# A change to a kernel

A Trainium2 kernel in raw Bass. Each change is traced through the code before it is run; then its result is given, and at the end why.

## The inputs

From the reference program:

~~~python
D_MODEL = 1024
BATCH = 1
SEQ = 512
DEPTH = 2
RET_HEADS = 4
RET_DK = 128
RET_DV = 128
FOX_HEADS = 8
FOX_DH = 64
D_FF = 2816
CHUNK = 128
Q_BLOCK = 128
ROPE_BASE = 10000.0
EPS = 1e-6
RET_QK = RET_HEADS * RET_DK
RET_V = RET_HEADS * RET_DV
FOX_W = FOX_HEADS * FOX_DH
IN_SPLITS = (RET_QK, RET_QK, RET_V, RET_V, FOX_W, FOX_W, FOX_W, FOX_HEADS, D_MODEL, D_MODEL)
IN_COLS = sum(IN_SPLITS)
BLOCK = 128
NORM_EPS = 1e-6
SWA_WINDOW = 128
SWA_HEADS = 4
SWA_KV_HEADS = 2
SWA_HEAD_DIM = 64
CONV_WIDTH = 256
CONV_K = 3
MLA_HEADS = 4
MLA_Q_RANK = 256
MLA_KV_RANK = 128
MLA_NOPE_DIM = 64
MLA_ROPE_DIM = 32
MLA_V_DIM = 64
ROPE_THETA = 10000.0
SB_HEADS = 4
SB_HEAD_DIM = 64
GROUP_WIDTH = 256
N_GROUPS = 4
D_MIX = GROUP_WIDTH * N_GROUPS
A_Q = SWA_HEADS * SWA_HEAD_DIM
A_KV = SWA_KV_HEADS * SWA_HEAD_DIM
SB_W = SB_HEADS * SB_HEAD_DIM
D_IN = int(sum(IN_SIZES))
SPLIT_IDX = [int(v) for v in np.cumsum(IN_SIZES)[:-1]]
_drawn_inputs = setup_inputs
def setup_inputs(seed=0):
    out = dict(first_inputs(seed))
    for name, value in second_inputs(seed + 1).items():
        if name != "x":
            out[name + "_2"] = value
    return out
def setup_inputs(seed=0):
    import zlib
    import numpy as np
    out = dict(_drawn_inputs(seed))
    spreads = {}
    factors = {'ret_norm': 3.362,
     'norm_ffn2': 2.733,
     'attn_sinks_2': 8.0,
     'conv_b_2': 8.0,
     'mla_q_norm_2': 5.922,
     'mla_kv_norm_2': 3.596}
    for name, (base, spread) in spreads.items():
        noise = np.random.default_rng([zlib.crc32(name.encode()), seed]).standard_normal(out[name].shape)
        drawn = base * np.exp(spread * noise) if base else spread * noise
        out[name] = __import__('jax').numpy.asarray(drawn.astype(out[name].dtype))
    for name, factor in factors.items():
        out[name] = (out[name] * factor).astype(out[name].dtype)
    return out
~~~

## The kernel

This version passes the check below. Parts that the changes do not touch are left out, as marked.

~~~python
from contextlib import ExitStack
import numpy as np
import concourse.bass as bass
import concourse.mybir as mybir
F32 = mybir.dt.float32
F32R = mybir.dt.float32r
I32 = mybir.dt.int32
BF16 = mybir.dt.bfloat16
ALU = mybir.AluOpType
ACT = mybir.ActivationFunctionType
AX_X = mybir.AxisListType.X
P = 128
D, S, DEPTH, F = 1024, 512, 2, 2816
KD = D // P
TT = S // P
KF = F // P
RH, RDK = 4, 128
FH, FDH = 8, 64
FF_LOW = 32
# ... lines 20 to 24 left out
SWH, SDH = 4, 64
BH, BDH = 4, 64
# ... lines 27 to 32 left out
NEG = -1e31
# ... lines 34 to 71 left out
V_CW = V_KVN + DEPTH
V_CB = V_CW + DEPTH * 6
# ... lines 74 to 83 stand in the diff
        self.four, self.more = four, more
    def __add__(self, panels):
# ... lines 86 to 98 left out
class Steps:
    def __init__(self, sem, *names, started=0):
        self.sem, self.names, self.n, self.started = sem, names, len(names), started
    def at(self, round_, name):
# ... lines 103 to 109 stand in the diff
            return stack.enter_context(nc.sbuf_tensor(name, shape, dt))
        def gap(name, size, stack=ctx):
            sb("gap_" + name, [P, size // 4], F32, stack)
        def sem(name):
            return ctx.enter_context(nc.semaphore(name))
        bank = [ctx.enter_context(nc.psum_tensor(f"bank{i}", [P, S], F32)) for i in range(8)]
# ... lines 116 to 132 left out
        cst = sb("cst", [P, N_CONST])
# ... lines 134 to 137 left out
        root = sb("root", [P, 1])
        start_a = sb("start_a", [P, 1])
# ... lines 140 to 147 stand in the diff
        uh = sb("uh", [P, KF, S], F32R, ffn)
        ul = sb("ul", [P, KF, S], F32R, ffn)
        ta = sb("ta", [P, S], F32, ffn)
        tb = sb("tb", [P, S], F32, ffn)
        sa = sb("sa", [P, S], F32, ffn)
        u32 = sb("u32", [P, S], F32, ffn)
        posi = sb("posi", [P, S], I32, ffn)
# ... lines 155 to 160 stand in the diff
        x2 = sb("x2", [P, KD, S], F32, last_ffn)
        last_ffn.close()
        mix = ExitStack()
# ... lines 164 to 169 left out
        heads = ExitStack()
# ... lines 171 to 231 left out
        qkv_mem = ExitStack()
# ... lines 233 to 264 left out
        msw = sb("msw", [P, S], F32, lat_mem)
        krs = sb("krs", [P, S], F32, lat_mem)
# ... lines 267 to 274 stand in the diff
        sinv = sb("sinv", [P, 2, TT], F32, qkv_mem)
        esk = sb("esk", [P, 2, TT], F32, qkv_mem)
        gsum = sb("gsum", [P, 4, TT], F32, qkv_mem)
        swa_mem = ExitStack()
# ... lines 279 to 281 left out
        swa_mem.close()
        gates = sb("gates", [P, KD, S], F32, qkv_mem)
        xt = sb("xt", [P, 2 * TT, S], F32, qkv_mem)
# ... lines 285 to 298 left out
        out_mem.close()
        hyb.close()
        raw_in = [sem(f"raw_in{i}") for i in range(RAW_SLOTS)]
        split_hi, split_lo = sem("split_hi_act"), sem("split_lo_dve")
# ... lines 303 to 308 stand in the diff
        stored = sem("stored")
        half_tile = sem("half_tile_dve")
# ... lines 311 to 319 left out
        fin_sd = Steps(sem("final_act"), "S2")
        fin_r = Steps(sem("final_dve"), "R1", "A", "B", "R2")
# ... lines 322 to 326 left out
        fin = Steps(sem("ffn_in_dve"), "A", "B", "U", "UL")
# ... lines 328 to 330 left out
        ffs = Steps(sem("forget_dve"), "H", "L", "Z", "ZB", "LF", "C", "CH", "CL0", "CL1")
        ffs_pe = Steps(sem("forget_pe"), "FF")
        ffs_act = Steps(sem("forget_act"), "ABS", "EXP", "LN")
        rg = Steps(sem("rg_dve"), "T", started=1)
        rg_act = Steps(sem("rg_act"), "S", started=1)
        ret_sc, ret_pv, ret_tr = (Steps(sem(f"ret_{k}_pe"), "P") for k in ("scores", "values", "turned"))
        ret = Steps(sem("ret_dve"), "Q", "QC", "QS", "QR", "K", "KC", "KS", "KR", "G0", "P0", "P1", "P2", "P3", "G1")
        ret_end = Steps(ret.sem, "Q", "QC", "QS", "QR", "K", "KC", "KS", "KR", "P0", "P1", "P2", "P3", "G0", "G1")
        ret_n = Steps(sem("ret_norm_dve"), "RC", "N0", "N1", "N2", "N3")
        ret_y = Steps(sem("ret_out_dve"), "Y", "YL")
        ret_sw = Steps(sem("ret_swap_act"), "Q0", "Q1", "K0", "K1")
        ret_sq = Steps(sem("ret_norm_act"), "S0", "S1", "S2", "S3", "SD")
        ret_h = Steps(sem("ret_out_act"), "YH")
        fx_set = sem("fox_set_dve")
        fx_s, fx_v = ([Steps(sem(f"fox_{k}_{e}_pe"), "P") for e in "ab"] for k in ("scores", "values"))
        fx_t = [Steps(sem(f"fox_turned_{e}_pe"), "T0", "T1", "T2") for e in "ab"]
        fx_y = Steps(sem("fox_out_pe"), "TR")
        fx_q = Steps(sem("fox_qk_dve"), "Q", "K")
# ... lines 349 to 356 left out
        mrg_d = Steps(sem("merge_dve"), "G", "R", "F", "M", "L")
        mrg_a = Steps(sem("merge_act"), "SR", "SF", "MH")
        trig = Steps(sem("trig_dve"), "F", "A", *[f"{w}{i}" for w in "sc" for i in range(7)])
# ... lines 360 to 362 left out
        lat = Steps(sem("latent_dve"), "SUM", "I", "GQ", "GK", "N0", "N1", "L0", "NK", "L1", "LK")
        lat_act = Steps(sem("latent_act"), "S0", "S1", "SK", "DQ", "DK", "H0", "H1", "HK")
# ... lines 365 to 369 left out
        conv = Steps(sem("conv_dve"), "C", "X", "U", "A", "B", "D", "G", "Y")
# ... lines 371 to 376 left out
        swa_hi = Steps(sem("swa_operands_act"), "K", "Q0", "Q1")
        swa_lo = Steps(sem("swa_operands_dve"), "K", "Q0", "Q1")
        stick_hi = Steps(sem("stick_operands_act"), "Q0", "K0", "Q1", "K1")
        stick_lo = Steps(sem("stick_operands_dve"), "Q0", "K0", "Q1", "K1")
        swa_sc = Steps(sem("swa_scores_pe"), "SC")
        swa_mx = Steps(sem("swa_max_dve"), "M", "S", "N")
        swa_ex = Steps(sem("swa_exp_act"), "X", "K")
        swa_pe = Steps(sem("swa_values_pe"), "T0", "T1", "V")
        swa_dve = Steps(sem("swa_values_dve"), "E", "Q", "R", "O")
# ... lines 386 to 392 stand in the diff
        gn_pe = Steps(sem("group_pe"), "COL", "T0", "T1", "T2", "BC")
        gn = Steps(sem("group_dve"), "SUM", "I0", "C", "N0", "N1", "I1", "N2", "DG", "B0", "B1")
        gn_act = Steps(sem("group_act"), "S1", "Q0", "Q1", "S0", "D0", "S2", "D1")
# ... lines 396 to 398 left out
        gate_h = Steps(sem("gated_hi_act"), "H")
        gate_l = Steps(sem("gated_lo_dve"), "L")
        sqrt_set = sem("sqrt_set_act")
        x_tr = Steps(sem("x_turned_pe"), "T")
# ... lines 403 to 405 left out
        out_sq = Steps(sem("out_squares_act"), "H", "Q0", "Q1", "Q2", "Q3")
# ... lines 407 to 410 left out
        next_h = Steps(sem("next_dve"), "RC", "H")
        next_tr = Steps(sem("next_turned_pe"), "T")
        next_hi = Steps(sem("next_hi_act"), "A", "B")
        next_lo = Steps(sem("next_lo_dve"), "A", "B")
# ... lines 415 to 420 left out
        STICK_AT = (0, 512, 1024, 896)
# ... lines 422 to 424 left out
        PIECES = ((0, 0, 512), (1, 512, 512), (2, 1024, 256))
# ... lines 426 to 437 left out
        def _(sp):
            sp.dma_start(raw[:, 0, :], stream[0]).then_inc(raw_in[0], 16)
            sp.dma_start(vecs[:], vec).then_inc(vec_in, 16)
            sp.dma_start(raw[:, 1, :], stream[1]).then_inc(raw_in[1], 16)
            for i in range(X_PARTS // 2, X_PARTS):
# ... lines 443 to 448 stand in the diff
                    sp.wait_ge(split_lo, g * RAW_SLOTS + (n + 1 - RAW_SLOTS))
                    sp.dma_start(raw[:, n, :], stream[g * RAW_SLOTS + n]).then_inc(raw_in[n], 16)
            for t in range(TT - 1):
                sp.wait_ge(*post.at((DEPTH - 1) * TT + t, "X"))
                sp.dma_start(out[t], x[:, 2 * t:2 * t + 2, :]).then_inc(stored, 16)
            sp.wait_ge(half_tile, 1)
            sp.dma_start(out[TT - 1, :, 0], x[:, KD - 2, :]).then_inc(stored, 16)
            sp.wait_ge(*post.at(DEPTH * TT - 1, "X"))
            sp.dma_start(out[TT - 1, :, 1], x[:, KD - 1, :]).then_inc(stored, 16)
            sp.wait_ge(stored, 16 * (TT + 1))
        @block.tensor
        def _(pe):
# ... lines 461 to 631 left out
            def forgetting(l, idx):
# ... lines 633 to 659 left out
                        fox_scores(it + 1, 0)
                col_panel(bank[0][:], idx)
# ... lines 662 to 668 stand in the diff
                    pair(t2, False, False)
                pair(pairs - 1, False, True)
            def transposes(p_, sem_):
                for b, blocks in ((6, (6, 7, 8, 9)), (7, (0, 3, 4, 5)), (5, (1, 2))):
                    for j, blk in enumerate(blocks):
                        last = pe.transpose(bank[b][:, j * P:(j + 1) * P], p_[:, blk * P:(blk + 1) * P], ident)
                    last.then_inc(sem_, 1)
            def merge(l, idx):
                banks = ((0, 3, 4), (1, 6, 7))
# ... lines 678 to 703 left out
            def mix_out(l, n, idx):
                for d in range(KD):
# ... lines 706 to 708 left out
                    for k in range(KD):
                        if d == 0:
                            pe.wait_ge(*mrg_d.at(l * KD + k, "L"))
# ... lines 712 to 733 left out
            def split_product(o, q, k, rows, q_cols, k_cols, start):
                (qh, ql), (kh, kl) = q, k
                pe.matmul(o, qh[rows, q_cols], kh[rows, k_cols], start=start, stop=False)
                pe.matmul(o, qh[rows, q_cols], kl[rows, k_cols], start=False, stop=False)
                return pe.matmul(o, ql[rows, q_cols], kh[rows, k_cols], start=False, stop=True)
            def swa_scores(m, h):
                pe.wait_ge(*swa_lo.at(m, f"Q{h % 2}"))
                rows = slice(SDH * (h // 2), SDH * (h // 2 + 1))
                q = aqh[:, h % 2, :], aql[:, h % 2, :]
                for tiles in (0, 2), (1, 3):
# ... lines 744 to 750 stand in the diff
                        c = 2 * P * (qt % 2)
                        k0 = max(qt - 1, 0) * P
                        n = (qt + 1) * P - k0
                        last = split_product(o[:, c + 2 * P - n:c + 2 * P], q, (akh, akl), rows,
                                             slice(qt * P, (qt + 1) * P), slice(k0, k0 + n), False)
                last.then_inc(swa_sc.sem, 1)
            def swa_turn(m, h):
                for b, blocks in ((6, (4, 5, 6, 7)), (7, (1, 2, 3))):
                    for j, blk in enumerate(blocks):
                        last = pe.transpose(bank[b][:, j * P:(j + 1) * P], pr[:, h % 2, blk * P:(blk + 1) * P], ident)
# ... lines 761 to 773 left out
            def stick_scores(m, h):
                pe.wait_ge(*stick_lo.at(m, f"K{h // 2}"))
                rows = slice(BDH * (h % 2), BDH * (h % 2 + 1))
                for j in range(TT):
                    b, c = STICK[j]
                    n = S - j * P
                    last = split_product(bank[STICK_BANKS[h % 2][b]][:, c:c + n], (dkh[:, h // 2, :], dkl[:, h // 2, :]),
                                         (dqh[:, h // 2, :], dql[:, h // 2, :]), rows, slice(j * P, (j + 1) * P),
# ... lines 782 to 799 stand in the diff
                for qt in range(TT):
                    for j in range(qt + 1):
                        at = STICK_AT[j] + (qt - j) * P
                        last = pe.matmul(bank[6][:, qt * BDH:(qt + 1) * BDH], lsg[:, h % 2, at:at + P],
                                         vtm[:, j, 2 * SDH + h * BDH:2 * SDH + (h + 1) * BDH],
                                         start=j == 0, stop=j == qt)
                last.then_inc(sb_pe.sem, 1)
# ... lines 807 to 815 left out
            def hybrid(m):
# ... lines 817 to 879 left out
                for i in range(MH // 2):
                    pe.wait_ge(*pj.at(m, f"A{i}"))
# ... lines 882 to 903 left out
                for h in range(MH):
# ... lines 905 to 909 left out
                    transposes(pr[:, h % 2, :], mla_pe.sem)
# ... lines 911 to 915 left out
                for h in range(SWH):
# ... lines 917 to 924 left out
                    else:
                        if m == 0:
                            pe.wait_ge(*x_tok.at(2 * TT - 1, "E"))
                        stick_scores(m, 0)
# ... lines 929 to 932 left out
                for h in range(BH):
                    it = m * BH + h
                    if h == 0:
# ... lines 936 to 945 stand in the diff
                    else:
                        pe.wait_ge(*gn.at(m, "SUM"))
                        pe.wait_ge(*sb_dve.at(m * BH + 2, "T"))
                        for t in range(TT):
                            last = pe.matmul(bank[4][:, t:t + 1], cgs[:, t * P:(t + 1) * P], ones[:, 0:1],
# ... lines 951 to 956 stand in the diff
                def turn(y, i):
# ... lines 958 to 963 left out
                pe.wait_ge(*sb_dve.at(m * BH + BH - 1, "T"))
# ... lines 965 to 976 left out
                for j, k in enumerate(READY):
# ... lines 978 to 980 left out
                    pe.wait_ge(*gate_l.at(m * KD + j, "L"))
# ... lines 982 to 991 left out
                def turn_next(t):
                    pe.wait_ge(*next_h.at(t, "H"))
# ... lines 994 to 1015 left out
                for t, tiles, turned in ((0, first, None), (1, first, None), (0, rest, 2), (1, rest, None),
                                         (2, first, 3), (2, rest, None), (3, first, None), (3, rest, None)):
                    pe.wait_ge(*next_lo.at(t, "AB"[tiles is rest]))
# ... lines 1019 to 1067 left out
        def _(act):
# ... lines 1069 to 1160 left out
            def fox_turned(it, e, first):
# ... lines 1162 to 1166 left out
                act.activation(fpt[:, e, P:3 * P], bank[5][:, 0:2 * P], ACT.Copy).then_inc(fx_c[e].sem, 1)
            def fox_out(it, t2, b):
                act.wait_ge(*fx_y.at(it, "TR"))
                act.activation(yfh[:, t2, :], bank[b][:], ACT.Copy).then_inc(fx_h.sem, 1)
# ... lines 1171 to 1199 left out
            def merge(l, idx):
                def tile(d, gate_at, out_at):
# ... lines 1202 to 1209 left out
                    act.activation(mh[:, d, :], mg[:], ACT.Copy).then_inc(mrg_a.sem, 1)
# ... lines 1211 to 1238 left out
            def stick_logs(m, h):
                it = m * BH + h
                buf = lsg[:, h % 2, :]
                act.wait_ge(*sb_sc.at(it, "Z"))
                for b, c, n in PIECES:
                    last = act.activation(buf[:, c:c + n], bank[STICK_BANKS[h % 2][b]][:, 0:n], ACT.Abs)
                last.then_inc(sb_ln.sem, 1)
                act.wait_ge(*sb_ln.at(it, "AB"))
# ... lines 1247 to 1252 stand in the diff
                    for i in range(tile, tile + tiles):
                        if q0.more + i + LEAD < N_PANELS:
# ... lines 1255 to 1273 left out
                for i, (name, dst) in enumerate((("N0", cqh[:, 0, :]), ("N1", cqh[:, 1, :]), ("NK", ckh[:]))):
                    act.wait_ge(*lat.at(m, name))
                    act.activation(dst, cn[:, i % 2, :], ACT.Copy).then_inc(lat_act.sem, 1)
# ... lines 1277 to 1279 left out
                for h in range(MH):
                    b = bank[4 + h]
                    act.activation(mq[0:M_NOPE, h, :], b[0:M_NOPE, :], ACT.Copy).then_inc(mla_act.sem, 1)
                    if h:
                        act.wait_ge(*mla.at(m, f"S{h - 1}"))
                    act.activation(msw[64:80, :], b[96:112, :], ACT.Copy).then_inc(mla_act.sem, 1)
                    act.activation(msw[96:112, :], b[64:80, :], ACT.Copy).then_inc(mla_act.sem, 1)
                ahead(BT_DQ, 3)
                act.wait_ge(*nope_pe.at(m, "N"))
                for h in range(MH):
                    own = slice(h % 2 * M_NOPE, (h % 2 + 1) * M_NOPE)
                    act.activation(mk[0:M_NOPE, h, :], bank[2 + h // 2][own, :], ACT.Copy).then_inc(kv_act.sem, 1)
                act.wait_ge(*kv.at(m, "KS"))
                act.wait_ge(*mla.at(m, f"S{MH - 1}"))
                act.activation(kx[64:112, :], krs[0:KR_W, :], ACT.Copy).then_inc(kv_act.sem, 1)
                act.activation(msw[64:80, :], krs[32:48, :], ACT.Copy).then_inc(kv_act.sem, 1)
                act.activation(msw[96:112, :], krs[0:16, :], ACT.Copy).then_inc(kv_act.sem, 1)
                act.wait_ge(*kv.at(m, "KR"))
                for h in range(1, MH):
                    act.activation(mk[64:112, h, :], mk[64:112, 0, :], ACT.Copy).then_inc(kv_act.sem, 1)
# ... lines 1300 to 1304 left out
                def rounded(st, dst, src):
                    act.activation(dst, src, ACT.Copy).then_inc(st.sem, 1)
                ahead(BT_DK, 2)
                mla_probs(m, 0)
                for h in range(MH):
# ... lines 1310 to 1325 left out
                    act.activation(prt[:, 6 * P:10 * P], bank[6][:], ACT.Copy).then_inc(mla_ev.sem, 1)
                    act.wait_ge(*mla_pe.at(it, "T2"))
                    act.activation(prt[:, P:3 * P], bank[5][:, 0:2 * P], ACT.Copy).then_inc(mla_ev.sem, 1)
# ... lines 1329 to 1332 left out
                def x_turned(batch):
                    if m or batch is None:
                        return
                    act.wait_ge(*x_tr.at(batch, "T"))
# ... lines 1337 to 1339 left out
                for h in range(SWH):
# ... lines 1341 to 1346 left out
                    act.activation(prt[:, 4 * P:8 * P], bank[6][:], ACT.Copy).then_inc(swa_ev.sem, 1)
# ... lines 1348 to 1356 left out
                        rounded(stick_hi, dkh[:, 1, :], dk[:, 1, :])
                    elif h == 2:
# ... lines 1359 to 1366 stand in the diff
                        if h:
                            act.wait_ge(*sb_pe.at(it - 1, "V"))
                        stick_logs(m, h + 1)
# ... lines 1370 to 1375 stand in the diff
                        act.wait_ge(*gn_act.at(m, "S1"))
                        group_squares(y_swa, 0)
                    if h == BH - 1:
                        act.wait_ge(*gn_act.at(m, "S0"))
                        act.activation(gstd[:, 0:2, :], gsum[:, 0:2, :], ACT.Sqrt, bias=eps[:], scale=1.0 / GROUP)\
                           .then_inc(gn_act.sem, 1)
                    act.wait_ge(*sb_pe.at(it, "V"))
                    act.activation(y_sb[:, :, h * BDH:(h + 1) * BDH],
                                   bank[6][:, 0:TT * BDH].rearrange("p (t c) -> p t c", c=BDH),
                                   ACT.Copy).then_inc(sb_act.sem, 1)
                act.wait_ge(*sb_act.at(m * BH + BH - 1, "O"))
                group_squares(y_sb, 2)
                act.wait_ge(*gn_act.at(m, "S2"))
# ... lines 1389 to 1391 left out
                def gate_hi(j):
                    act.wait_ge(*gate_y.at(m * KD + j, "Y"))
                    act.activation(ygh[:, READY[j], :], yg[:, j % 2, :], ACT.Copy).then_inc(gate_h.sem, 1)
# ... lines 1395 to 1407 left out
                act.dma_start(g_post[:], rows[2 * m]).then_inc(rows_in, 16)
                if m < DEPTH - 1:
                    act.dma_start(g_next[:], rows[2 * m + 1]).then_inc(rows_in, 16)
# ... lines 1411 to 1417 left out
                def out_std(t):
                    if t < TT - 1:
                        act.wait_ge(*out_pe.at(m, f"T{t}"))
# ... lines 1421 to 1437 left out
                def next_high(t):
                    act.wait_ge(*next_tr.at(t, "T"))
# ... lines 1440 to 1526 left out
        def _(dve):
# ... lines 1528 to 1762 left out
            def merge(l, idx):
                def tile(d, q, gate_at, out_at):
# ... lines 1765 to 1775 left out
                    dve.tensor_tensor(mg[:], mr[:], mf[:], ALU.add).then_inc(mrg_d.sem, 1)
# ... lines 1777 to 1791 left out
            def reduced(w, dst, shift, ready):
# ... lines 1793 to 1799 left out
                dve.tensor_scalar(k, a, 1 / full, shift, ALU.mult, ALU.add).then_inc(trig.sem, 1)
                dve.wait_ge(*trig.at(0, w + "0"))
                dve.tensor_scalar(k, k, 12582912.0, 12582912.0, ALU.add, ALU.subtract).then_inc(trig.sem, 1)
# ... lines 1803 to 1809 left out
                dve.tensor_scalar(dst, dst, shift * full, limit, ALU.add, ALU.min).then_inc(trig.sem, 1)
# ... lines 1811 to 1837 left out
                                  sinv[:, h % 2, :].rearrange("p (t c) -> p t c", c=1).to_broadcast([P, TT, SDH]),
                                  ALU.mult).then_inc(st.sem, 1)
# ... lines 1840 to 1859 stand in the diff
                    for i in range(tile, tile + tiles):
                        if q0.more + i + LEAD < N_PANELS:
# ... lines 1862 to 1888 left out
                dve.wait_ge(*lat_act.at(m, "S1"))
                dve.tensor_tensor(qsq[:, 0, :], qsq[:, 0, :], qsq[:, 1, :], ALU.add).then_inc(lat.sem, 1)
# ... lines 1891 to 1901 left out
                def latent(i):
                    src, g, b = ((cq[:, 0, :], m * 2 + V_QN, 5), (cq[:, 1, :], m * 2 + (V_QN + 1), 5),
                                 (ckv[:], m + V_KVN, 6))[i]
                    if i == 2:
                        dve.wait_ge(*lat.at(m, "L0"))
                    dve.scalar_tensor_tensor(out=cn[:, i % 2, :], in0=src, scalar=vecs[:, bass.ds(g, 1)],
                                             in1=bank[b][:], op0=ALU.mult, op1=ALU.mult).then_inc(lat.sem, 1)
                def latent_lo(i):
                    high, low = ((cqh[:, 0, :], cql[:, 0, :]), (cqh[:, 1, :], cql[:, 1, :]), (ckh[:], ckl[:]))[i]
                    dve.wait_ge(*lat_act.at(m, ("H0", "H1", "HK")[i]))
                    dve.tensor_tensor(low, cn[:, i % 2, :], high.bitcast(F32), ALU.subtract).then_inc(lat.sem, 1)
# ... lines 1913 to 1931 left out
                for h in range(MH):
# ... lines 1933 to 1938 left out
                    dve.tensor_tensor(mq[R, h, :], t1[R, :], t2[R, :], ALU.add).then_inc(mla.sem, 1)
# ... lines 1940 to 1960 left out
                def conv_step(c):
# ... lines 1962 to 1971 left out
                    elif j == 1:
# ... lines 1973 to 1980 left out
                        for k, name in ((1, "A"), (2, "B")):
                            dve.wait_ge(*conv.at(it, name))
                            dve.scalar_tensor_tensor(out=cy[:], in0=cu[:, k:k + S], scalar=vecs[:, bass.ds(w + k, 1)],
                                                     in1=cy[:], op0=ALU.mult, op1=ALU.add).then_inc(conv.sem, 1)
# ... lines 1985 to 1998 left out
                def rest(st, hi, name, dst, src, rounded):
                    dve.wait_ge(*hi.at(m, name))
                    dve.tensor_tensor(dst, src, rounded.bitcast(F32), ALU.subtract).then_inc(st.sem, 1)
# ... lines 2002 to 2005 left out
                for h in range(MH):
# ... lines 2007 to 2011 left out
                    dve.tensor_copy(prt[:, 3 * P:6 * P], bank[7][:, P:4 * P]).then_inc(mla_dve.sem, 1)
# ... lines 2013 to 2029 left out
                for h in range(SWH):
# ... lines 2031 to 2033 left out
                    dve.tensor_copy(prt[:, P:4 * P], bank[7][:, 0:3 * P]).then_inc(swa_dve.sem, 1)
                    dve.wait_ge(*swa_ex.at(it, "K"))
# ... lines 2036 to 2050 left out
                    if h == SWH - 1:
                        dve.wait_ge(*gn_act.at(m, "Q1"))
                        dve.tensor_tensor(cgs[:], cgs[:], cxs[:], ALU.add).then_inc(gn.sem, 1)
                stick_log_sums(m, 0)
# ... lines 2055 to 2060 stand in the diff
                    last.then_inc(sb_dve.sem, 1)
                    if h < BH - 1:
# ... lines 2063 to 2080 left out
                def gated(j):
                    d, it = READY[j], m * KD + j
                    if j >= 2:
                        dve.wait_ge(*gate_l.at(it - 2, "L"))
# ... lines 2085 to 2095 left out
                    else:
                        i = (0, None, 1, 2)[d // 2]
                        dve.wait_ge(*gate_s.at(m * KD + d, "S"))
                        dve.wait_ge(*gn_pe.at(m, f"T{i}"))
# ... lines 2100 to 2102 left out
                def gated_lo(j):
                    dve.wait_ge(*gate_h.at(m * KD + j, "H"))
                    dve.tensor_tensor(ygl[:, READY[j], :], yg[:, j % 2, :], ygh[:, READY[j], :].bitcast(F32),
                                      ALU.subtract).then_inc(gate_l.sem, 1)
# ... lines 2107 to 2118 left out
                dve.wait_ge(*out_sq.at(m, "H"))
                dve.tensor_scalar(zrest[:], zsum[:, 0, :], 1.0 / D, EPS, ALU.mult, ALU.add).then_inc(out_rest.sem, 1)
                dve.wait_ge(rows_in, (3 if m else 2) * 16)
                def residual(t):
# ... lines 2123 to 2126 left out
                    if m < DEPTH - 1 and t >= 2:
                        dve.wait_ge(*next_tr.at(t - 2, "T"))
                    for c in range(2):
# ... lines 2130 to 2132 left out
                        if it == DEPTH * TT - 1:
                            dve.wait_ge(*post.at(it, f"Z{c}"))
                            dve.tensor_tensor(x[:, 2 * t + c, :], x[:, 2 * t + c, :], hn[:, t % 2, c * S:(c + 1) * S],
                                              ALU.add).then_inc((half_tile, post.sem)[c], 1)
# ... lines 2137 to 2151 left out
                def next_low(t):
                    for c in range(2):
                        tiles, tok = slice(c * (KD // 2), (c + 1) * (KD // 2)), slice(t * P, (t + 1) * P)
                        dve.wait_ge(*next_hi.at(t, "AB"[c]))
                        dve.tensor_tensor(xl[:, tiles, tok],
                                          bank[OUT_BANKS[c][t]][:].rearrange("p (d c) -> p d c", c=P),
                                          xh[:, tiles, tok].bitcast(F32), ALU.subtract).then_inc(next_lo.sem, 1)
# ... lines 2159 to 2181 left out
            for d in range(KD):
# ... lines 2183 to 2187 left out
                dve.scalar_tensor_tensor(out=xl[:, d, :], in0=x[:, d, :], scalar=vecs[:, d:d + 1],
                                         in1=xh[:, d, :].bitcast(F32), op0=ALU.mult,
                                         op1=ALU.subtract).then_inc(prep.sem, 1)
# ... lines 2191 to 2199 left out
            dve.tensor_tensor(gains2[:], vecs[:, FINAL * KD:(FINAL + 1) * KD],
                              vecs[:, (FINAL + 1) * KD:(FINAL + 2) * KD], ALU.mult).then_inc(gains_set, 1)
# ... lines 2202 to 2213 stand in the diff
                    reduced("c", turn, 0.25, "s6")
                ffn_out(l * 2, n, p0 + FFN_IN)
                dve.wait_ge(tab_in, l * 48 + 48)
                dve.tensor_copy(ffh[:], ffraw[:]).then_inc(ffs.sem, 1)
                dve.wait_ge(*ffs.at(l, "H"))
                dve.tensor_tensor(ffl[:], ffraw[:], ffh[:].bitcast(F32), ALU.subtract).then_inc(ffs.sem, 1)
                low(p0 + AT_RV + LEAD)
                norm_chain(n, 1, lambda: [low(p0 + AT_RV + p + LEAD) for p in (1, 2)])
                for dst, at, banks in ((v_ret, AT_RV, (4, 5, 6, 7)), (v_fox, AT_FV, (0, 1, 2, 3))):
# ... lines 2223 to 2234 left out
                for h in range(RH):
# ... lines 2236 to 2239 left out
                    if h == 0:
                        dve.wait_ge(*ffs_act.at(l, "LN"))
                        dve.scalar_tensor_tensor(out=fz[0:FF_W], in0=fz[0:FF_W], scalar=0.0, in1=fa[0:FF_W],
                                                 op0=ALU.min, op1=ALU.subtract).then_inc(ffs.sem, 1)
                        dve.wait_ge(*ffs.at(l, "LF"))
                        dve.tensor_tensor_scan(cum[0:FF_W, :], ones[0:FF_W, 0:1].to_broadcast([FF_W, S]), fz[0:FF_W], 0.0,
                                               ALU.mult, ALU.add).then_inc(ffs.sem, 1)
# ... lines 2247 to 2249 left out
                        for half in HALVES:
                            rows = slice(half.start + FF_LOW, half.start + FF_LOW + FH)
# ... lines 2252 to 2262 left out
                for d in range(KD):
                    dve.wait_ge(panel_done, (p0 + AT_WOUT + d).done())
                    dve.tensor_tensor(x[:, d, :], bank[2 + 3 * (d % 2)][:], x[:, d, :], ALU.add).then_inc(resid.sem, 1)
# ... lines 2266 to 2275 left out
            for d in range(1, KD):
# ... lines 2277 to 2279 left out
                dve.tensor_tensor(x2[:, 0, :], x2[:, 0, :], x2[:, d, :], ALU.add).then_inc(fin_acc.sem, 1)
            def both_norms(between):
# ... lines 2282 to 2285 left out
                dve.wait_ge(*fin_r.at(0, "A"))
                dve.tensor_tensor(std2, std2, r1_col, ALU.mult).then_inc(fin_r.sem, 1)
                dve.wait_ge(*fin_sd.at(0, "S2"))
# ... lines 2289 to 2298 left out
def table_of_constants():
    c = np.zeros((P, N_CONST), np.float32)
    i, j = np.arange(P)[:, None], np.arange(P)[None, :]
    c[:, C_ID:C_ID + P] = i == j
# ... lines 2303 to 2314 stand in the diff
    c[64:64 + half, C_FREQ] = freqs
# ... lines 2316 to 2321 stand in the diff
    gap = np.arange(S)[None, :] - np.arange(P)[:, None]
    t = np.where(gap[:, None, :] >= 0, gamma[None, :, None] ** np.maximum(gap, 0)[:, None, :], 0) * RDK ** -0.5
    return t.astype(np.float32)
def rope_table():
    half = RDK // 2
    inv = np.float32(10000.0) ** (-np.arange(0, RDK, 2, dtype=np.float32) / np.float32(RDK))
    ang = (np.arange(S, dtype=np.float32)[None, :] * inv[:, None]).astype(np.float64)
    t = np.zeros((P, 2, S))
    t[0:half, 0] = t[half:, 0] = np.cos(ang)
    t[0:half, 1], t[half:, 1] = -np.sin(ang), np.sin(ang)
    return t.astype(np.float32)
# ... lines 2333 to 2341 left out
    both = w_in.reshape(2, KD // 2, P, 2, KF, P).transpose(4, 0, 2, 1, 3, 5).reshape(2 * KF, P, PANEL)
# ... lines 2343 to 2383 left out
def kernel(**inputs):
# ... lines 2385 to 2389 left out
    stream = np.concatenate(panels)
    assert len(stream) == N_PANELS
    vec = np.zeros((P, N_VEC), np.float32)
# ... lines 2393 to 2401 left out
    vec[:, V_CB:V_CB + DEPTH * 2] = columns(a["conv_b_2"])
    vec[:, V_SINK:V_SINK + DEPTH * SWH] = a["attn_sinks_2"].reshape(1, -1)
    for r in GATE_ROWS:
        vec[r:r + FH, V_BF:V_BF + DEPTH] = a["b_forget"].T
    w_ff = a["w_in"][:, :, 3584:3592].reshape(DEPTH, KD, P, FH).transpose(0, 2, 1, 3)
    ff = np.zeros((DEPTH, P, FF_COLS), np.float32)
    by_tile = ff[:, :, :KD * FF_W].reshape(DEPTH, P, KD, FF_W)
    for r in GATE_ROWS:
        by_tile[..., r:r + FH] = w_ff
    rows = np.stack([a["norm_post_2"][0], a["norm_pre_2"][1], a["norm_post_2"][1]])
# ... lines 2412 to 2418 stand in the diff
    }
    nc = bacc.Bacc("TRN2", target_bir_lowering=False, num_devices=1, dynamic_dma_scratch_size=1024)
    args = [nc.dram_tensor(k, v.shape, mybir.dt.from_np(v.dtype), kind="ExternalInput").ap() for k, v in arrays.items()]
    out = nc.dram_tensor("out", [TT, P, 2, S], F32, kind="ExternalOutput").ap()
    build(nc, *args, out)
    r = run_bass_kernel_spmd(nc, [arrays], core_ids=[0])
    return r.results[0]["out"].reshape(1, S, D).copy()
~~~

## The check

Each version is built for the chip and then run in the instruction-level simulator with its race detector on. The run must end, and the outputs must be finite and agree with the reference within bounds. A version can fail by a data race, a semaphore race, a deadlock, NaN or inf, wrong values, a read of memory that it has not written, or a refusal by the build. The simulator fills memory that was never written with NaN and refuses most reads of bytes that still belong to an earlier tile.

## Change 1, to the kernel above

~~~diff
--- before.py
+++ after.py
@@ -74,10 +74,10 @@
 V_BF = V_CB + DEPTH * 2
 V_SINK = V_BF + DEPTH
 N_VEC = V_SINK + DEPTH * SWH
-C_ID, C_ONE, C_NONE, C_NTRI, C_CAUSAL, C_SWA, C_SWA0, C_STRICT, C_KEEP = (
-    0, 128, 256, 384, 512, 640, 896, 1152, 1280)
-C_FREQ, C_HOT = 1408, 1409
+C_ID, C_ONE, C_NONE, C_NTRI, C_KEEP = 0, 128, 256, 384, 512
+C_FREQ, C_HOT = 640, 641
 N_CONST = C_HOT + FH
+MASK_CAUSAL, MASK_SWA, MASK_SWA0, MASK_STRICT, N_MASK = 0, 128, 384, 640, 768
 READY = (0, 1, 4, 5, 6, 7, 2, 3)
 class At:
     def __init__(self, four, more):
@@ -103,7 +103,7 @@
         return self.sem, round_ * self.n + (self.names.index(name) + 1 + self.started)
     def before(self, round_):
         return self.sem, round_ * self.n + self.started
-def build(nc, stream, x_in, vec, const, decay, rope, ff_w, pos, rows, out):
+def build(nc, stream, x_in, vec, const, mask, decay, rope, ff_w, pos, rows, out):
     ctx = ExitStack()
     with ctx:
         def sb(name, shape, dt=F32, stack=ctx):
@@ -140,8 +140,9 @@
         cos2 = sb("cos2", [P, S])
         sin2 = sb("sin2", [P, S])
         ident, ones = cst[:, C_ID:C_ID + P], cst[:, C_ONE:C_ONE + P]
-        masks = sb("masks", [P, C_KEEP - C_CAUSAL], BF16)
+        masks = sb("masks", [P, N_MASK], BF16)
         ident16 = sb("ident16", [P, P], BF16)
+        minus = sb("minus", [P, 2 * P], F32R)
         causal = masks[:, 0:P]
         ffn = ExitStack()
         gap("uh", 192, ffn)
@@ -155,6 +156,7 @@
         ang = sb("ang", [P, S], F32, ffn)
         turn = sb("turn", [P, S], F32, ffn)
         whole = sb("whole", [P, S], F32, ffn)
+        mask32 = sb("mask32", [P, N_MASK], F32, ffn)
         ffn.close()
         last_ffn = ExitStack()
         gap("x2", 192 + 2 * KF * S * 4, last_ffn)
@@ -267,8 +269,13 @@
         kx = sb("kx", [P, S], F32, lat_mem)
         lat_mem.close()
         lsg = sb("lsg", [P, 2, 10 * P], F32, qkv_mem)
-        spl = sb("spl", [P, 2, 10 * P], F32, qkv_mem)
-        pr, prt = lsg, spl[:, 0, :]
+        spl_mem = ExitStack()
+        prt = sb("prt", [P, 10 * P], F32, spl_mem)
+        spl = sb("spl", [P, 10 * P], F32, spl_mem)
+        spl_mem.close()
+        sph = sb("sph", [P, 10 * P], F32R, qkv_mem)
+        spo = sb("spo", [P, 10 * P], F32R, qkv_mem)
+        pr = lsg
         smx = sb("smx", [P, 2, TT], F32, qkv_mem)
         snm = sb("snm", [P, 2, TT], F32, qkv_mem)
         ssum = sb("ssum", [P, 2, TT], F32, qkv_mem)
@@ -303,6 +310,7 @@
         panel_done = sem("panel_done")
         x_part = [sem(f"x_part{i}") for i in range(X_PARTS)]
         vec_in, const_in, pos_in = sem("vec_in"), sem("const_in"), sem("pos_in")
+        mask_in = sem("mask_in")
         tab_in = sem("tab_in")
         memsets = sem("memsets")
         mask_set = sem("mask_set")
@@ -386,7 +394,9 @@
         swa_ev = Steps(sem("swa_values_act"), "E0")
         sb_sc = Steps(sem("stick_scores_pe"), "Z")
         sb_ln = Steps(sem("stick_log_act"), "AB", "EX", "LN")
-        sb_keep = Steps(sem("stick_log_dve"), "SP", "LS", "K")
+        sb_keep = Steps(sem("stick_log_dve"), "S0", "S1", "K0", "S2", "K1", "K2")
+        sb_hi = Steps(sem("stick_rounded_act"), "H0", "H1", "H2")
+        sb_lo = Steps(sem("stick_rest_dve"), "LS", "L0", "L1", "L2")
         sb_pe = Steps(sem("stick_values_pe"), "A", "V")
         sb_dve = Steps(sem("stick_values_dve"), "T")
         sb_act = Steps(sem("stick_values_act"), "P", "O")
@@ -443,6 +453,7 @@
                 d = slice(i * KD // X_PARTS, (i + 1) * KD // X_PARTS)
                 sp.dma_start(x[:, d, :], x_in[:, d, :]).then_inc(x_part[i], 16)
             sp.dma_start(cst[:], const).then_inc(const_in, 16)
+            sp.dma_start(mask32[:], mask).then_inc(mask_in, 16)
             sp.dma_start(posi[:], pos).then_inc(pos_in, 16)
             with sp.Fori(1, N_PANELS // RAW_SLOTS) as g:
                 for n in range(RAW_SLOTS):
@@ -662,7 +673,7 @@
                 ret_turn(l * RH + RH - 1)
                 col_panel(bank[1][:], idx + 1)
                 pe.wait_ge(*ret_y.at(l * RH + RH - 1, "Y"))
-                pe.wait_ge(mask_set, 2)
+                pe.wait_ge(mask_set, 3)
                 fox_scores(l * pairs, 0)
                 pair(0, True, False)
                 for t2 in range(1, pairs - 1):
@@ -744,7 +755,7 @@
                     for qt in tiles:
                         o = bank[SWA_BANKS[qt // 2]]
                         c = 2 * P * (qt % 2)
-                        mask = (C_SWA if qt else C_SWA0) - C_CAUSAL
+                        mask = MASK_SWA if qt else MASK_SWA0
                         pe.matmul(o[:, c:c + 2 * P], ident16[:], masks[:, mask:mask + 2 * P], start=True, stop=False)
                     for qt in tiles:
                         o = bank[SWA_BANKS[qt // 2]]
@@ -782,18 +793,21 @@
                                          slice(j * P, S), True)
                 last.then_inc(sb_sc.sem, 1)
             def stick_after(m, h):
-                pe.wait_ge(*sb_keep.at(m * BH + h, "K"))
+                it = m * BH + h
                 for i in range(TT):
                     b, c = STICK[i]
                     o = bank[STICK_BANKS[h % 2][b]]
-                    for j in range(i, TT):
+                    for j in range(i, TT) if i else (0, 1, 3, 2):
+                        if i == 0 and j < TT - 1:
+                            pe.wait_ge(*sb_lo.at(it, f"L{j}"))
                         n = S - j * P
                         at = STICK_AT[j]
-                        tri = cst[:, C_NTRI:C_NTRI + P] if j == i else cst[:, C_NONE:C_NONE + P]
-                        pe.matmul(o[:, c + (j - i) * P:c + S - i * P], tri, spl[:, h % 2, at:at + n],
-                                  start=j == i, stop=False)
-                    strict = C_STRICT - C_CAUSAL
-                    last = pe.matmul(o[:, c:c + P], ident16[:], masks[:, strict:strict + P], start=False, stop=True)
+                        tri = minus[:, P:2 * P] if j == i else minus[:, 0:P]
+                        for part in (sph, spo):
+                            pe.matmul(o[:, c + (j - i) * P:c + S - i * P], tri, part[:, at:at + n],
+                                      start=j == i and part is sph, stop=False)
+                    last = pe.matmul(o[:, c:c + P], ident16[:], masks[:, MASK_STRICT:MASK_STRICT + P],
+                                     start=False, stop=True)
                 last.then_inc(sb_pe.sem, 1)
             def stick_values(m, h):
                 pe.wait_ge(*sb_act.at(m * BH + h, "P"))
@@ -936,10 +950,7 @@
                         fill(m, MH + SWH)
                         pe.wait_ge(*swa_dve.at(m * SWH + SWH - 1, "O"))
                         pe.wait_ge(*gate_in.at(m * KD + 1, "G"))
-                    if h < BH - 1:
-                        if h:
-                            pe.wait_ge(*sb_dve.at(it - 1, "T"))
-                        stick_scores(m, h + 1)
+                        stick_scores(m, 1)
                     stick_after(m, h)
                     if h < BH - 1:
                         fill(m, MH + SWH + 1 + h)
@@ -951,6 +962,9 @@
                                              start=True, stop=True)
                         last.then_inc(gn_pe.sem, 1)
                         fill(m, 12)
+                    if h < BH - 2:
+                        pe.wait_ge(*sb_dve.at(it, "T"))
+                        stick_scores(m, h + 2)
                     if h:
                         pe.wait_ge(*sb_act.at(it - 1, "O"))
                     stick_values(m, h)
@@ -1247,6 +1261,12 @@
                 act.activation(buf, buf, ACT.Exp, scale=-1.0).then_inc(sb_ln.sem, 1)
                 act.wait_ge(*sb_ln.at(it, "EX"))
                 act.activation(buf, buf, ACT.Ln, bias=ones[:, 0:1]).then_inc(sb_ln.sem, 1)
+            def stick_rounded(m, h):
+                if h:
+                    act.wait_ge(*sb_pe.at(m * BH + h - 1, "A"))
+                for i, (b, c, n) in enumerate(PIECES):
+                    act.wait_ge(*sb_keep.at(m * BH + h, f"K{i}"))
+                    act.activation(sph[:, c:c + n], spl[:, c:c + n], ACT.Copy).then_inc(sb_hi.sem, 1)
             def hybrid(m):
                 q0 = At(0, SECOND + m * LAYER2)
                 def ahead(tile, tiles=1):
@@ -1359,8 +1379,9 @@
                         act.wait_ge(*conv.at(m * 2 + 1, "Y"))
                         for i, dst in enumerate((cgs, cxs)):
                             act.activation(dst[:], y_conv[:, i, :], ACT.Square).then_inc(gn_act.sem, 1)
+                stick_logs(m, 0)
                 ahead(BT_GATE + 2)
-                stick_logs(m, 0)
+                stick_rounded(m, 0)
                 for h in range(BH):
                     it = m * BH + h
                     if h < BH - 1:
@@ -1370,6 +1391,7 @@
                     act.wait_ge(*sb_dve.at(it, "T"))
                     act.activation(lsg[:, h % 2, :], lsg[:, h % 2, :], ACT.Exp).then_inc(sb_act.sem, 1)
                     if h < BH - 1:
+                        stick_rounded(m, h + 1)
                         ahead(BT_GATE + 3 + h)
                     if h == 0:
                         act.wait_ge(*swa_dve.at(m * SWH + SWH - 1, "O"))
@@ -1840,20 +1862,34 @@
             def stick_log_sums(m, h):
                 it = m * BH + h
                 banks = STICK_BANKS[h % 2]
+                buf = lsg[:, h % 2, :]
                 dve.wait_ge(*sb_ln.at(it, "LN"))
+                if h:
+                    dve.wait_ge(*sb_pe.at(it - 1, "A"))
+                def softplus(i):
+                    b, c, n = PIECES[i]
+                    dve.scalar_tensor_tensor(out=spl[:, c:c + n], in0=bank[banks[b]][:, 0:n], scalar=0.0,
+                                             in1=buf[:, c:c + n], op0=ALU.max, op1=ALU.add).then_inc(sb_keep.sem, 1)
+                def keep(i, *tiles):
+                    dve.wait_ge(*sb_keep.at(it, f"S{i}"))
+                    for j in tiles:
+                        c = STICK_AT[j]
+                        last = dve.tensor_tensor(spl[:, c:c + P], spl[:, c:c + P], cst[:, C_KEEP:C_KEEP + P], ALU.mult)
+                    last.then_inc(sb_keep.sem, 1)
+                softplus(0)
+                softplus(1)
+                keep(0, 0)
+                softplus(2)
+                keep(1, 1, 3)
+                keep(2, 2)
                 for b, c, n in PIECES:
-                    last = dve.scalar_tensor_tensor(out=spl[:, h % 2, c:c + n], in0=bank[banks[b]][:, 0:n], scalar=0.0,
-                                                    in1=lsg[:, h % 2, c:c + n], op0=ALU.max, op1=ALU.add)
-                last.then_inc(sb_keep.sem, 1)
-                dve.wait_ge(*sb_keep.at(it, "SP"))
-                for b, c, n in PIECES:
-                    last = dve.scalar_tensor_tensor(out=lsg[:, h % 2, c:c + n], in0=bank[banks[b]][:, 0:n], scalar=0.0,
-                                                    in1=lsg[:, h % 2, c:c + n], op0=ALU.min, op1=ALU.subtract)
-                last.then_inc(sb_keep.sem, 1)
-                for c in STICK_AT:
-                    last = dve.tensor_tensor(spl[:, h % 2, c:c + P], spl[:, h % 2, c:c + P],
-                                             cst[:, C_KEEP:C_KEEP + P], ALU.mult)
-                last.then_inc(sb_keep.sem, 1)
+                    last = dve.scalar_tensor_tensor(out=buf[:, c:c + n], in0=bank[banks[b]][:, 0:n], scalar=0.0,
+                                                    in1=buf[:, c:c + n], op0=ALU.min, op1=ALU.subtract)
+                last.then_inc(sb_lo.sem, 1)
+                for i, (b, c, n) in enumerate(PIECES):
+                    dve.wait_ge(*sb_hi.at(it, f"H{i}"))
+                    dve.tensor_tensor(spo[:, c:c + n], spl[:, c:c + n], sph[:, c:c + n].bitcast(F32), ALU.subtract)\
+                       .then_inc(sb_lo.sem, 1)
             def hybrid(m):
                 q0 = At(0, SECOND + m * LAYER2)
                 def ahead(tile, tiles=1):
@@ -2055,6 +2091,7 @@
                 gate_load(2)
                 for h in range(BH):
                     dve.wait_ge(*sb_pe.at(m * BH + h, "A"))
+                    dve.wait_ge(*sb_lo.at(m * BH + h, "LS"))
                     for b, c, n_ in PIECES:
                         last = dve.tensor_tensor(lsg[:, h % 2, c:c + n_], lsg[:, h % 2, c:c + n_],
                                                  bank[STICK_BANKS[h % 2][b]][:, 0:n_], ALU.add)
@@ -2202,12 +2239,14 @@
             dve.wait_ge(const_in, 16)
             norm_chain(0, 7)
             dve.tensor_copy(ident16[:], ident).then_inc(mask_set, 1)
-            dve.tensor_copy(masks[:], cst[:, C_CAUSAL:C_KEEP]).then_inc(mask_set, 1)
+            dve.tensor_copy(minus[:], cst[:, C_NONE:C_NTRI + P]).then_inc(mask_set, 1)
             for l in range(DEPTH):
                 p0 = At(l * (LAYER1 // SLOTS), 0)
                 ffn_in(l * 2, l * 3, p0, FIRST_BANKS[0])
                 n = l * 3 + 1
                 if l == 0:
+                    dve.wait_ge(mask_in, 16)
+                    dve.tensor_copy(masks[:], mask32[:]).then_inc(mask_set, 1)
                     dve.wait_ge(pos_in, 16)
                     angles()
                     reduced("s", ang, 0.0, "A")
@@ -2303,12 +2342,6 @@
     c[:, C_ONE:C_ONE + P] = 1
     c[:, C_NONE:C_NONE + P] = -1
     c[:, C_NTRI:C_NTRI + P] = -1.0 * (i > j)
-    c[:, C_CAUSAL:C_CAUSAL + P] = np.where(j <= i, 0, NEG)
-    c[:, C_SWA:C_SWA + P] = np.where(j > i, 0, NEG)
-    c[:, C_SWA + P:C_SWA + 2 * P] = np.where(j <= i, 0, NEG)
-    c[:, C_SWA0:C_SWA0 + P] = NEG
-    c[:, C_SWA0 + P:C_SWA0 + 2 * P] = np.where(j <= i, 0, NEG)
-    c[:, C_STRICT:C_STRICT + P] = np.where(j > i, 0, NEG)
     c[:, C_KEEP:C_KEEP + P] = j > i
     half = M_ROPE // 2
     freqs = np.float32(10000.0) ** (-np.arange(half, dtype=np.float32) / np.float32(half))
@@ -2316,6 +2349,16 @@
     c[96:96 + half, C_FREQ] = freqs
     for r in GATE_ROWS:
         c[r:r + FH, C_HOT:C_HOT + FH] = np.eye(FH)
+    return c
+def table_of_masks():
+    c = np.zeros((P, N_MASK), np.float32)
+    i, j = np.arange(P)[:, None], np.arange(P)[None, :]
+    c[:, MASK_CAUSAL:MASK_CAUSAL + P] = np.where(j <= i, 0, NEG)
+    c[:, MASK_SWA:MASK_SWA + P] = np.where(j > i, 0, NEG)
+    c[:, MASK_SWA + P:MASK_SWA + 2 * P] = np.where(j <= i, 0, NEG)
+    c[:, MASK_SWA0:MASK_SWA0 + P] = NEG
+    c[:, MASK_SWA0 + P:MASK_SWA0 + 2 * P] = np.where(j <= i, 0, NEG)
+    c[:, MASK_STRICT:MASK_STRICT + P] = np.where(j > i, 0, NEG)
     return c
 def decay_table():
     gamma = 1 - 2.0 ** (-5 - np.arange(RH))
@@ -2412,7 +2455,8 @@
     arrays = {
         "stream": stream,
         "x_t": np.ascontiguousarray(a["x"][0].T.reshape(KD, P, S).transpose(1, 0, 2)),
-        "vec": vec, "const": table_of_constants(), "decay": decay_table(), "rope": rope_table(),
+        "vec": vec, "const": table_of_constants(), "mask": table_of_masks(),
+        "decay": decay_table(), "rope": rope_table(),
         "ff_w": ff,
         "pos": np.ascontiguousarray(np.broadcast_to(a["positions_2"][0].astype(np.int32), (P, S))),
         "rows": np.ascontiguousarray(np.broadcast_to(rows[:, None], (len(rows), P, D))),
~~~

### Trace

1. The diff, in order.
   - Constants: five mask blocks leave `cst`. `N_CONST` goes from 1417 to 649 and `N_MASK` is 768.
   - `build` gains the argument `mask`. New buffers are `minus` (F32R, 256 columns) and `mask32` (in `ffn`).
   - `spl` becomes single-buffered. `prt` and `spl` live in `spl_mem`, which closes before `sph` and `spo` are allocated.
   - Semaphores: `mask_in`, `sb_hi` and `sb_lo` are new, and `sb_keep` has six steps.
   - SP: one more DMA. PE: `mask_set` is waited to 3, the mask offsets are renamed, `stick_after` uses split operands, and `stick_scores(h + 2)` moves behind `stick_after(h)`.
   - ACT: `stick_rounded` is added, and `stick_logs(m, 0)` moves above `ahead(BT_GATE + 2)`.
   - DVE: `stick_log_sums` is cut into pieces, a wait on `LS` is added, and the mask copies move. Host: the mask table and the array order change.

2. Tables. `cst[:, C_NONE:C_NTRI + P]` is columns 256 to 512, which is 256 wide and fits `minus`. So `minus[:, 0:P]` is all -1 and `minus[:, P:2 * P]` is the triangle, as `stick_after` uses them. The mask offsets 0, 128, 384 and 640 match the old ones less `C_CAUSAL`. The array order `const, mask, decay` matches the signature. The table lines write all 768 columns.

3. `mask_set`. The increments are `ident16`, `minus` and `masks`, making three in DVE order. PE waits for 3 before fox scores. The third comes after `ffn_in` for l = 0, behind `mask_in` at 16, and does not depend on fox. `minus` is first read much later, under the same wait.

4. Space. `cst` loses 3072 bytes per partition and `minus` adds 1024. `masks` keeps its width. `prt` plus `spl` is 2 × 5120 bytes, as is `sph` plus `spo`, and equals the old `spl`. `ffn` grows by 3072 above eight 2048-byte tiles. That equals what `cst` gave up, but `minus` still adds 1024 at the `ffn` peak; growth is small.

5. Can a mix buffer overwrite `mask32` before its copy? The copy stands right after `ffn_in` on DVE, ahead of `angles()` and of `ffn_out`. Buffers that need the results of `ffn_out` come later. The waits of the table DMAs are left out and settle nothing here.

6. Aliasing. `sph` takes the bytes of `prt` and `spo` takes those of `spl`, at equal offsets. `spo[:, c:c + n] = spl - sph` is therefore elementwise in place with equal element size, on one DVE instruction. Does anything read `spl` as F32 afterwards? `stick_rounded` for piece i has finished, because DVE waits on `H{i}`. The pieces 0–512, 512–1024 and 1024–1280 are disjoint, so L0 does not touch what H1 still reads.

7. Does `sph` overwrite `prt` while SWA head 3 reads it? `stick_rounded(m, 0)` waits on K0, and DVE reaches that inside `stick_log_sums(m, 0)`. The preceding code wrote `spl[:, 0]`, the same bytes as `prt`, at that very DVE point; the new write is one semaphore later. PE's wait for the final `O` stands before `stick_after`. The DVE lines between 2036 and 2050 that carry `O` are left out, but no earlier write into those bytes was introduced.

8. DVE counts. Program order is softplus(0), softplus(1), keep(0), softplus(2), keep(1), keep(2). That increments S0, S1, K0, S2, K1, K2, exactly the name order. `STICK_AT` is (0, 512, 1024, 896): tile 0 is in piece 0, tiles 1 and 3 in piece 1, tile 2 in piece 2. So K1 covers 512 and 896, and K2 covers 1024. The LS writes of `buf` follow the wait on S2, so all softplus reads of `buf` are complete.

9. `stick_after`, i = 0: the order is 0, 1, 3, 2, with waits on L0, L1, none, L2. Tile 3 at 896 to 1024 lies in piece 1, so L1 covers it. Rows i = 1 to 3 come after all three. `start` is set only for j == i with `sph`, and j = i covers the whole group width, so every later matmul adds. Row 3 shares a bank with row 1, whose group has already ended. The Trainium skill's PSUM page says a first matmul clears written-bits and not data, so row 1 keeps its sums. Both operands are F32R.

10. Bank reuse within one head: LS on DVE precedes L0, and PE waits on L0, so the scores are read before `stick_after(h)` overwrites them. ACT's Abs read comes earlier, through LN.

11. Moved scores. Iteration 0 issues `stick_scores(m, 1)`, then `stick_after(0)`, waits T(0), then issues scores(2) into set 0. Iteration 1 does scores(3) after T(1); iterations 2 and 3 issue none. `Z` arrives as 0, 1, 2, 3. T(h) is the last read of that set, so the overwrite is ordered.

12. Single buffers across heads. DVE waits `sb_pe` A(it - 1) before softplus, and ACT waits the same before `sph`. A is the last matmul of `stick_after`, and matmuls complete in order by the Trainium skill's tensor engine page. For m = 1, head 0, DVE had already waited A of head 3 in the preceding hybrid.

13. Deadlock, h = 0. ACT does `stick_logs(0)` on Z(0), then `ahead`, then waits K0; DVE makes K0 after LN(0), then waits H0. PE fills, issues scores(1), and waits L0. Then A(0), T(0), scores(2), P(0) and V(0). ACT runs `stick_logs(1)` before T(0), then Exp and `stick_rounded(1)`, which needs K(1) after A(0). That is acyclic. Middle trip: ACT waits V(0) and Z(2), both issued in PE iteration 0. Last trip: no scores and no rounding remain for head 4.

14. Panel splits. Could DVE's low split wait for an ACT high split that now sits behind `stick_rounded(h + 1)`, while K(h + 1) waits behind that low split? This depends on whether `stick_log_sums(h + 1)` is first after `if h < BH - 1:`. Those DVE lines are left out. For h = 0, `stick_logs` needs only PE's Z(0), and `ahead` still comes before `stick_rounded`, so no cycle is printed.

15. Numerics. `spl` is split into `sph` and its remainder, and -1 is exact, so the sum keeps nearly fp32 precision. Log-sigmoid uses the unchanged `buf`. The wait on `LS` before T is already implied by A.

16. The riskiest access is the in-place `spo` over `spl`, closed by `H{i}` before and `sb_pe.at(it - 1, "A")` on the next head. The remaining doubt is the unprinted split order on DVE. The forecast is a pass.

Verdict before the run: it passes the check (chance of passing: 80 in 100).

### Result

The version passed the check.

## Why change 1 passed

A near version failed with a data race:

~~~text
PsumBankConflict: PSUM bank conflict (core 0): DVE READ(bank2) and the earlier PE WRITE(bank2) both use PSUM bank 2, partitions 0-31, and nothing orders them: the earlier instruction is PE instruction #10912 and engine DVE is only synchronized with PE instructions through #10874.
Prior Instruction I-7541 :  PE Matmult out=[dt.float32@bank2_set:[[512, 128], [1, 512]]] in=[dt.float32r@spo_set:[[1280, 128], [1, 512]], dt.float32r@minus_set+128:[[256, 128], [1, 128]]] start_tensor_calc=False stop_tensor_calc=False tile_size=(128, 128) tile_position=(0, 0) 
[cut]
~~~

From that version to this one:

~~~diff
--- before.py
+++ after.py
@@ -397,5 +397,5 @@
         sb_keep = Steps(sem("stick_log_dve"), "S0", "S1", "K0", "S2", "K1", "K2")
         sb_hi = Steps(sem("stick_rounded_act"), "H0", "H1", "H2")
-        sb_lo = Steps(sem("stick_rest_dve"), "L0", "L1", "L2", "LS")
+        sb_lo = Steps(sem("stick_rest_dve"), "LS", "L0", "L1", "L2")
         sb_pe = Steps(sem("stick_values_pe"), "A", "V")
         sb_dve = Steps(sem("stick_values_dve"), "T")
@@ -1883,12 +1883,12 @@
                 keep(1, 1, 3)
                 keep(2, 2)
+                for b, c, n in PIECES:
+                    last = dve.scalar_tensor_tensor(out=buf[:, c:c + n], in0=bank[banks[b]][:, 0:n], scalar=0.0,
+                                                    in1=buf[:, c:c + n], op0=ALU.min, op1=ALU.subtract)
+                last.then_inc(sb_lo.sem, 1)
                 for i, (b, c, n) in enumerate(PIECES):
                     dve.wait_ge(*sb_hi.at(it, f"H{i}"))
                     dve.tensor_tensor(spo[:, c:c + n], spl[:, c:c + n], sph[:, c:c + n].bitcast(F32), ALU.subtract)\
                        .then_inc(sb_lo.sem, 1)
-                for b, c, n in PIECES:
-                    last = dve.scalar_tensor_tensor(out=buf[:, c:c + n], in0=bank[banks[b]][:, 0:n], scalar=0.0,
-                                                    in1=buf[:, c:c + n], op0=ALU.min, op1=ALU.subtract)
-                last.then_inc(sb_lo.sem, 1)
             def hybrid(m):
                 q0 = At(0, SECOND + m * LAYER2)
~~~

The place most easily broken is the score bank. In `stick_log_sums` the DVE reads `bank[banks[b]]` twice, in `softplus` (max) and in the log-sigmoid (min), and `stick_after` then overwrites the same banks with `start=j == i and part is sph`. PE's only gate on DVE there is `pe.wait_ge(*sb_lo.at(it, f"L{j}"))`. In this version the min reads are issued and increment `LS` before the L0 to L2 subtractions, and `sb_lo` counts in that order, so L0's value cannot be reached before `LS` has been counted. The reads have therefore finished before the first overwrite.

The near version issued the min loop after the L subtractions and named the steps `"L0", "L1", "L2", "LS"`. PE, released by L0, wrote bank 2 while DVE had still to read it. The message names that pair: a DVE READ of bank2 against a PE matmult whose input is `spo_set`, 512 wide, with `minus_set+128`, the `j == i` triangle of `stick_after`. DVE was synchronized with PE only through #10874, and the write is #10912.

The deciding rule is the message's: two engines using one bank and partitions need an order. The PSUM skill page also requires guarding by bank and quadrant.

The trace in hindsight. Step 10 decided it: "LS on DVE precedes L0, and PE waits on L0", which is exactly the order the near version lacked.

Step 1 miscounts: four named masks, which are six 128-column blocks and 768 columns in all, leave `cst`, not five blocks; its totals for `N_CONST` and `N_MASK` are right, and nothing else rests on the count. 

Step 14 left its question open because the DVE lines after `if h < BH - 1:` are left out; the pass settles that this version does not deadlock in the simulator. Steps 5 and 7 also rested partly on left-out lines (the table DMA waits and the lines around the SWA `O`), and the pass shows no race there under the checker. Step 4 formed no total; the build accepted the space. Behaviour on a chip: not run.

To carry over. When a consumer's wait is split into per-piece counts so that it may start overwriting a PSUM bank early, check that every other engine's read of that bank is counted before the first piece's count, not merely issued in the same routine.
